# A change to a kernel

A Trainium2 kernel in raw Bass. Each change is traced through the code before it is run; then its result is given, and at the end why.

## The inputs

From the reference program:

~~~python
D_MODEL = 1024
BATCH = 1
SEQ = 512
DEPTH = 1
EPS = 1e-6
CONV_WIDTH = 4
N_BRANCHES = 3
GMLP_WIDTH = D_MODEL
GMLP_GROUPS = 8
GMLP_GROUP_DIM = GMLP_WIDTH // GMLP_GROUPS
GMLP_CHUNK = 128
LRU_WIDTH = D_MODEL
LRU_HEADS = 8
LRU_HEAD_DIM = LRU_WIDTH // LRU_HEADS
LRU_C = 8.0
SSD_WIDTH = D_MODEL
SSD_HEAD_DIM = 64
SSD_HEADS = SSD_WIDTH // SSD_HEAD_DIM
SSD_GROUPS = 4
SSD_HEADS_PER_GROUP = SSD_HEADS // SSD_GROUPS
SSD_STATE = 128
SSD_CHUNK = 128
SSD_CONV_DIM = SSD_WIDTH + 2 * SSD_GROUPS * SSD_STATE
MLP_HIDDEN = 4 * D_MODEL
GMLP_IN = 2 * GMLP_WIDTH
LRU_IN = 2 * LRU_WIDTH
SSD_IN = SSD_WIDTH + SSD_CONV_DIM + SSD_HEADS
GATE_IN = N_BRANCHES * D_MODEL
D_IN = GMLP_IN + LRU_IN + SSD_IN + GATE_IN
SPLIT_POINTS = (GMLP_IN,
                GMLP_IN + LRU_IN,
                GMLP_IN + LRU_IN + SSD_WIDTH,
                GMLP_IN + LRU_IN + SSD_WIDTH + SSD_CONV_DIM,
                GMLP_IN + LRU_IN + SSD_IN)
DEPTH_2 = 2
MEM_LEN = 256
D_FF = 2816
def setup_inputs(seed=0):
    out = dict(first_inputs(seed))
    for name, value in second_inputs(seed + 1).items():
        if name != "x":
            out[name + "_2"] = value
    return out
def setup_inputs(seed=0):
    import zlib
    import numpy as np
    out = dict(_drawn_inputs(seed))
    spreads = {}
    factors = {'lru_b_r': 5.982,
     'lru_b_i': 3.912,
     'ffn1_norm_2': 5.429,
     'mix_norm_2': 3.491,
     'conf_dw_b_2': 6.214,
     'conf_ln_g_2': 36.245,
     'conf_ln_b_2': 36.623,
     'xa_norm_2': 8.0,
     'mem_norm_2': 8.0,
     'ffn2_norm_2': 8.0,
     'final_norm_2': 32.283}
    for name, (base, spread) in spreads.items():
        noise = np.random.default_rng([zlib.crc32(name.encode()), seed]).standard_normal(out[name].shape)
        drawn = base * np.exp(spread * noise) if base else spread * noise
        out[name] = __import__('jax').numpy.asarray(drawn.astype(out[name].dtype))
    for name, factor in factors.items():
        out[name] = (out[name] * factor).astype(out[name].dtype)
    return out
~~~

## The kernel

This version passes the check below. Parts that the changes do not touch are left out, as marked.

~~~python
from contextlib import ExitStack
import numpy as np
import concourse.bass as bass
from concourse import mybir
P = 128
S = 512
D = 1024
KT = D // P
NB = S // P
MEM = 256
EPS = 1e-6
LN_EPS_2 = 1e-5
# ... lines 13 to 19 left out
IDX_SCALE = 0.0625
# ... lines 21 to 27 left out
BATCHES = [
# ... lines 29 to 36 left out
COL = {}
# ... lines 38 to 40 left out
        COL[_n] = _b * P + _r
# ... lines 42 to 83 left out
LANDED = []
# ... lines 85 to 108 left out
        self.sem, self.name, self.n = sem, name, 0
    def mark(self, *key):
        self.n += 1
        Signal.marks[self.name, key] = self.n
        return 1
    def at(self, *key):
        return Signal.marks.get((self.name, key), 1)
# ... lines 116 to 119 left out
def build_program(nc, A, out):
    names = [n for n, _, _ in PHASES]
    last_pair = TOTAL - 1
    with ExitStack() as ctx:
# ... lines 124 to 129 left out
        raw = sb("raw", [P, 2, KT, 256])
        w_hi = sb("w_hi", [P, 2, KT, P], F32R)
        w_lo = sb("w_lo", [P, 2, KT, P], F32R)
# ... lines 133 to 139 left out
        ident, ones, causal, rot, qcausal = (consts[:, i * P:(i + 1) * P] for i in range(5))
        inv_freq = consts[:, 5 * P:5 * P + 1]
        par = sb("par", [P, 4 * P])
        temps = sb("temps", [P, 6 * S])
        stat = sb("stat", [P, S])
        rstd = sb("rstd", [P, S])
        small = sb("small", [P, 256])
        size = 37 * S + 8
        arena = sb("arena", [P, size])
        def tmp(i, n=S):
            return temps[:, i * S:i * S + n]
        def at(off, *shape):
            n = int(np.prod(shape))
            assert off + n <= size, (off, shape, size)
            v = arena[:, off:off + n]
            if len(shape) == 1:
                return v
            dims = "abcd"[:len(shape)]
            return v.rearrange(f"p ({' '.join(dims)}) -> p {' '.join(dims)}", **dict(zip(dims[:-1], shape[:-1])))
        def col(name, i=0, rows=P):
            if isinstance(i, int):
                return par[0:rows, COL[name] + i:COL[name] + i + 1]
            return par[0:rows, bass.ds(i + COL[name], 1)]
        G = [ctx.enter_context(nc.psum_tensor(f"G{i}", [P, S], F32)) for i in range(4)]
        B = [ctx.enter_context(nc.psum_tensor(f"B{i}", [P, S], F32)) for i in range(4)] + G
        s_load = [sem("s_load0"), sem("s_load1")]
        s_whi, s_wlo = sem("s_weights_hi"), sem("s_weights_lo")
        s_mm, s_free = sem("s_panels_multiplied"), sem("s_pairs_evacuated")
        s_par_more = sem("s_more_params_in")
        s_ao, s_yh, s_yl = sem("s_evacuated_part"), sem("s_y_hi"), sem("s_y_lo")
        s_x = [sem(f"s_x_in{t}") for t in range(NB)]
        s_const, s_par, s_gw, s_gb, s_lw, s_sp, s_mem, s_pos, s_out = (sem("s_" + n) for n in (
# ... lines 172 to 174 left out
        norm_a, norm_v = signal("s_norm_act"), signal("s_norm_vector")
        turn_a, turn_v = signal("s_turned_out_act"), signal("s_turned_out_vector")
# ... lines 177 to 191 left out
        T = S
# ... lines 193 to 195 left out
        vt = arena[:, 16 * T:24 * T]
        v_tok = at(24 * T, NB, D)
        w_sp = at(32 * T, 8, P)
        w_spT = at(34 * T, 8, P)
        g_bc, b_bc, bs_bc = at(0, D), at(D, D), at(2 * D, D)
        x_in = at(8 * T, NB, D)
        xs = at(24 * T, NB, D)
        x_sums, x_rstd = small[:, 220:224], small[:, 224:228]
        h_gained = arena[:, 8 * T:16 * T]
        prow = at(16 * T, 4, P)
        lru_w = at(8 * T, 2, 8, P)
        xpad = [at(x * T, S + 3) for x in (32, 36)]
        lt = [at(x * T, T) for x in (24, 25, 22, 23, 26, 27, 28, 29, 12, 13, 14, 15, 30, 31)]
        lru_y = arena[:, 16 * T:24 * T]
        xbc = arena[:, 8 * T:24 * T]
        sst = stat[:, 0:384].rearrange("p (c n) -> p c n", c=NB)
        chunk_decay = stat[:, 384:448].rearrange("p (c h) -> p c h", c=NB)
        acs = rstd
        stk, dt_z, dt_abs, dt_exp, dt_relu, dt_log, dt_a, dt_b = (at((24 + i) * T, T) for i in range(8))
# ... lines 215 to 220 left out
        half_bias = small[:, 232:240]
# ... lines 222 to 229 left out
        mem_in = at(6 * T, 2, D)
# ... lines 231 to 238 left out
        w_tok = small[:, 128:144].rearrange("p (t h) -> p t h", h=4)
# ... lines 240 to 248 left out
        p_sums, p_inverse = small[:, 16:32], small[:, 32:48]
# ... lines 250 to 254 left out
        xv = at(33 * T, 2, D)
# ... lines 256 to 324 left out
        def load_x(eng, t):
            eng.dma_start(x_in[:, t, :], A["x"][0, t * P:(t + 1) * P, :]).then_inc(s_x[t], 16)
        def load_params(eng, b):
            r = 0
            for n, c in BATCHES[b]:
                v = A[n]
                if len(v.shape) > 1:
                    v = v.rearrange({2: "a b -> (a b)", 3: "a b c -> (a b c)"}[len(v.shape)])
                eng.dma_start(prow[r:r + c, b, :], v.rearrange("(r p) -> r p", p=P)).then_inc(s_par if b == 0 else s_par_more, 16)
                r += c
# ... lines 335 to 374 left out
        def _(sp):
            load_x(sp, 0)
            load_x(sp, 1)
            for name in names:
                def load(i, n, q, landed):
                    if not isinstance(n, int) or n >= 2:
# ... lines 381 to 386 stand in the diff
                sp.wait_ge(*((turn_v.sem, turn_v.at("out", t, 1)) if t % 2 else (turn_a.sem, turn_a.at("out", t, 1))))
                sp.dma_start(out[0, t * P:(t + 1) * P, :], v_out(t)).then_inc(s_out, 16)
            sp.wait_ge(s_out, 16 * NB)
        def ssd_pe(pe, take, turn, panel_of_gb):
            rows_in, rest_in = (0,), (1, 2, 3, 6, 7, 0)
            def row(hh):
# ... lines 393 to 456 left out
                        pe.wait_ge(conv_p.sem, conv_p.at("add", l, adds["conf", CONV_TAPS - 1, k]))
# ... lines 458 to 497 left out
        def cross_pe(pe, l, take, turn, half_query, part_of_output):
# ... lines 499 to 501 left out
            def scores(s):
# ... lines 503 to 509 left out
                m.then_inc(full.sem, full.mark("xs", l, s))
# ... lines 511 to 541 left out
        def _(pe):
# ... lines 543 to 570 left out
            def panel(k, bank, hi, lo, tiles, n, ready=None):
                m = None
                for kt in tiles:
                    if ready:
                        ready(k, kt)
                    for t, (a, b) in enumerate(((w_hi, hi), (w_hi, lo), (w_lo, hi))):
# ... lines 577 to 581 left out
            def pair(name, i, n, q, first, second, width, ready=None, after=None):
                if not isinstance(n, int) or n >= 2:
                    pe.wait_ge(s_free, n - 1)
                for k, (hi, lo) in enumerate((first, second)):
                    pe.wait_ge(s_wlo, 2 * n + (k + 1))
# ... lines 587 to 596 left out
            def norm_pe(r, n=S):
                bank = take(("norm", r), (norm_v, ("var", r)))
                pe.wait_ge(norm_v.sem, norm_v.at("summed", r, KT - 1))
                pe.matmul(bank[:, 0:n], ones, stat[:, 0:n], start=True, stop=True)\
# ... lines 601 to 606 left out
            def sums_after_first(r):
                return lambda i, k: norm_pe(r) if (i, k) == (0, 0) else None
            def y_ready(base, nk):
                def ready(k, kt):
                    if k == 0:
                        pe.wait_ge(s_yl, base - (nk - 1 - kt))
# ... lines 613 to 625 stand in the diff
                pe.wait_ge(norm_v.sem, norm_v.at("lo", 0, kt))
                for t, (a, b) in enumerate(((w_hi, n_hi), (w_hi, n_lo), (w_lo, n_hi))):
                    m = pe.matmul(G[0][0:16, :], a[:, 1, kt, 0:16], b[:, kt * S:(kt + 1) * S],
                                  start=(kt == 0 and t == 0), stop=(kt == KT - 1 and t == 2))
            m.then_inc(s_mm, 2)
# ... lines 631 to 636 stand in the diff
                    pe.matmul(bank[:, 0:64], ones[0:16, :], small[0:16, 32:96], start=True, stop=True)\
                      .then_inc(full.sem, full.mark("ends"))
                if (i, k) == (3, 0):
                    pe.wait_ge(ssd_a.sem, ssd_a.at("stk"))
                    turn(("sst",), [stk[:, c * P:(c + 1) * P] for c in range(NB)], (ssd_a, ("sst",)))
            gemm("v", normed, unroll=True, after=turn_x)
# ... lines 643 to 679 left out
            def half_kv(l, x):
                name, i, k, n = kv_panel(l, x // 2)
                if x % 2 == 0:
# ... lines 683 to 686 left out
                    pe.wait_ge(s_wlo, 2 * n + k + 1)
                hi, lo = normed_for(name)
                for kt in range(4 * (x % 2), 4 * (x % 2) + 4):
                    if x < 2:
                        pe.wait_ge(norm_v.sem, norm_v.at("mem_lo", l, kt))
                    for t, (a, b) in enumerate(((w_hi, hi), (w_hi, lo), (w_lo, hi))):
# ... lines 693 to 696 left out
            def half_query(l, x):
                i, k, n = x // 4, x % 4 // 2, P0[f"xq{l}"] + x // 4
                if x % 2 == 0:
# ... lines 700 to 703 left out
                    pe.wait_ge(s_wlo, 2 * n + k + 1)
# ... lines 705 to 713 left out
            def part_of_mixed(l, k, tiles):
                n = P0[f"mwo{l}"]
                if tiles[0] == 2:
                    pe.wait_ge(s_free, n)
                    pe.wait_ge(s_wlo, 2 * n + k + 1)
# ... lines 719 to 730 left out
            def part_of_output(l, k, tiles):
                n = P0[f"xo{l}"]
                if tiles[0] == 0:
                    pe.wait_ge(s_free, n)
                    pe.wait_ge(s_wlo, 2 * n + k + 1)
# ... lines 736 to 743 left out
            def panel_of_gb(p):
                i, k = p // 2, p % 2
                n = P0["gb"] + i
                if p == 0:
                    pe.wait_ge(lru_v.sem, lru_v.at("lo", KT - 1))
# ... lines 749 to 752 left out
                pe.wait_ge(s_wlo, 2 * n + k + 1)
# ... lines 754 to 757 left out
            def group_sums(g):
                bank = take(("zsum", g), (z_v, ("var", g)))
                for k in range(2):
                    pe.wait_ge(z_a.sem, z_a.at("square", g, k))
# ... lines 762 to 770 left out
            def both_sums(i, k):
                if (i, k) == (0, 0):
                    norm_pe(2)
                    bank = take(("norm", 4), (norm_v, ("var", 4)))
                    pe.wait_ge(norm_v.sem, norm_v.at("summed", 4, KT - 1))
                    pe.matmul(bank[:, :], ones, tmp(4), start=True, stop=True).then_inc(full.sem, full.mark("norm", 4))
# ... lines 777 to 784 left out
            def out_first_half(i, k):
                if (i, k) == (2, 1):
                    pe.wait_ge(norm_a.sem, norm_a.at("gained", 3))
# ... lines 788 to 851 left out
            pe.wait_ge(norm_v.sem, norm_v.at("summed", 14, KT - 1))
# ... lines 853 to 856 left out
            pe.wait_ge(norm_a.sem, norm_a.at("gained", KT - 1))
# ... lines 858 to 902 left out
                    act.wait_ge(conv_p.sem, conv_p.at("add", l, a - 4))
                ins = act.activation(tap_buffers[a % 4], src, ACT.Copy, scale=w)
            ins.then_inc(conv_a.sem, conv_a.mark("product", l, kind_, t, k))
        def mem_hi(act, l, j):
            act.activation(cut(normed_for(f"xk{l}")[0], j)[:, 0:MEM], cut(memn, j, MEM), ACT.Copy, scale=col("mem_norm_2", 8 * l + j))\
               .then_inc(norm_a.sem, norm_a.mark("mem_hi", l, j))
        def dsa_act(act, l, prep, product):
# ... lines 910 to 922 left out
            for i in range(-2, len(steps)):
                s, p = i + 2, kv_finished(i)
                if s < len(steps):
# ... lines 926 to 928 left out
                    act.activation(att_p(s)[:, 0:w], att_p(s)[:, 0:w], ACT.Exp, scale=-1.0, bias=small[:, s % 4:s % 4 + 1],
                                   accum_out=p_sums[:, c:c + 1]).then_inc(dsa_a.sem, dsa_a.mark("exp", l, s))
# ... lines 931 to 948 left out
                if i == short_step:
                    for k in range(2):
                        act.wait_ge(conv_p.sem, conv_p.at("short", l, k))
                        act.activation(cut(mixed_, 2 + k), tmp(2 + k), ACT.Copy).then_inc(conv_a.sem, conv_a.mark("hi", l, 2 + k))
                if i >= 11 and (i - 11) % 8 == 0:
                    out_hi(act, l, (i - 11) // 8)
                if i == root_step:
                    act.wait_ge(conv_v.sem, conv_v.at("stat", l, 1))
                    act.activation(stat[:, :], stat[:, :], ACT.Sqrt).then_inc(conv_a.sem, conv_a.mark("std", l))
# ... lines 958 to 963 left out
            for k in range(2):
                act.wait_ge(conv_a.sem, conv_a.at("y", l, k))
                act.activation(cut(mixed_, k), cv[k], ACT.Copy).then_inc(conv_a.sem, conv_a.mark("hi", l, k))
# ... lines 967 to 970 left out
        def out_hi(act, l, b):
            act.wait_ge(full.sem, full.at("ot", l, b))
            act.activation(block_of(inner_of(f"mwo{l}")[0], b), out_bank(l, b), ACT.Copy).then_inc(split_a.sem, split_a.mark("dsa", l, b))
        def cross_act(act, l, prep):
            for i in range(-2, len(cross_steps)):
# ... lines 976 to 981 left out
                if s < len(cross_steps):
# ... lines 983 to 985 left out
                    act.activation(xp[s % 2], B[BANK.get(("xs", l, s), 0)][:, 0:MEM], ACT.Exp, scale=1.0 / 16.0,
                                   bias=small[:, 152 + s % 2:153 + s % 2],
                                   accum_out=small[:, 154 + s % 2:155 + s % 2]).then_inc(xa_a.sem, xa_a.mark("exp", l, s))
# ... lines 989 to 1008 left out
        def _(act):
            chain = [0]
            def link(ins):
                chain[0] += 1
                ins.then_inc(s_act, 1)
                act.wait_ge(s_act, chain[0])
            def prep(n, q, landed, k):
                if isinstance(n, int) and n + 1 > last_pair:
                    return
                act.wait_ge(s_load[1 - q], landed)
                act.wait_ge(s_mm, 2 * n + (k + 1))
                act.activation(w_hi[:, k], raw[:, 1 - q, :, k * P:(k + 1) * P], ACT.Copy).then_inc(s_whi, 1)
# ... lines 1021 to 1033 left out
            def squared_relu(name, r=None):
                def body(i, n, q, landed):
                    def square(k):
# ... lines 1037 to 1040 left out
                        act.activation(cut(y_hi, 2 * i + k), tmp(2 * q + k), ACT.Square).then_inc(s_yh, 1)
# ... lines 1042 to 1051 left out
            def swiglu(name, r=None):
                def body(i, n, q, landed):
                    prep(n, q, landed, 0)
                    if name == "f1u00" and isinstance(i, int) and i == 0:
                        act.wait_ge(norm_v.sem, norm_v.at("var", 4))
                        act.activation(tmp(4), tmp(4), ACT.Sqrt).then_inc(norm_a.sem, norm_a.mark("std", 4))
# ... lines 1058 to 1064 left out
                    act.activation(cut(inner_of(name)[0], i), tmp(2 + q), ACT.Copy).then_inc(s_yh, 1)
# ... lines 1066 to 1073 left out
            def root(r, n=S):
                act.wait_ge(norm_v.sem, norm_v.at("var", r))
                act.activation(stat[:, 0:n], stat[:, 0:n], ACT.Sqrt).then_inc(norm_a.sem, norm_a.mark("std", r))
            def norm_tile(r, j, gain=None, g0=0):
                if gain:
                    act.activation(cut(norm_buffers(r)[0], j), cut(h, j), ACT.Copy, scale=col(gain, g0 + j))\
                       .then_inc(norm_a.sem, norm_a.mark("hi", r, j))
                if j >= 3:
                    act.wait_ge(norm_v.sem, norm_v.at("summed", r, j - 2))
                act.activation(tmp(j % 2) if j else stat[:, :], cut(h, j), ACT.Square)\
                   .then_inc(norm_a.sem, norm_a.mark("square", r, j))
# ... lines 1085 to 1094 left out
            def gained_square(j):
                if j >= 3:
                    act.wait_ge(norm_v.sem, norm_v.at("summed", 4, j - 2))
                act.activation(tmp(2 + j % 2) if j else tmp(4), cut(h, j), ACT.Square, scale=col("final_norm_g", j))\
                   .then_inc(norm_a.sem, norm_a.mark("square", 4, j))
            def gained(j):
                act.activation(cut(h_gained, j), cut(h, j), ACT.Copy, scale=col("final_norm_2", j))\
                   .then_inc(norm_a.sem, norm_a.mark("gained", j))
                if j == 5:
                    for t in range(NB):
                        act.wait_ge(full.sem, full.at("out", t, 0))
                        act.activation(v_out(t)[:, 0:S], B[BANK.get(("out", t, 0), 0)][:, :], ACT.Copy)\
                           .then_inc(turn_a.sem, turn_a.mark("out", t, 0))
# ... lines 1108 to 1137 stand in the diff
            act.activation(dt_exp[0:16, :], dt_abs[0:16, :], ACT.Exp, scale=-1.0).then_inc(ssd_a.sem, ssd_a.mark("exp"))
            act.wait_ge(s_sp, 32)
            act.activation(small[0:16, 178:179], small[0:16, 177:178], ACT.Exp).then_inc(ssd_a.sem, ssd_a.mark("a"))
            for i in range(4):
                n = P0["v"] + i
                for k in range(2):
                    prep(n, n % 2, LANDED[n + 1], k)
# ... lines 1145 to 1150 left out
                    if (i, k) == (2, 1):
                        act.wait_ge(ssd_v.sem, ssd_v.at("to_end"))
                        act.activation(stk[32:48, :], acs[0:16, :], ACT.Copy)
                        act.activation(stk[64:80, :], dt_b[0:16, :], ACT.Exp).then_inc(ssd_a.sem, ssd_a.mark("stk"))
                        act.activation(small[:, 16:24], par[:, COL["lru_lambda"]:COL["lru_lambda"] + 8], ACT.Abs)\
                           .then_inc(lru_a.sem, lru_a.mark("abs"))
                        act.wait_ge(lru_a.sem, lru_a.at("abs"))
                        act.activation(small[:, 16:24], small[:, 16:24], ACT.Exp, scale=-1.0)\
# ... lines 1159 to 1162 left out
                    if (i, k) == (3, 1):
                        act.wait_ge(full.sem, full.at("sst"))
                        act.activation(sst, B[BANK.get(("sst",), 0)][:, :].rearrange("p (c n) -> p c n", c=NB)[:, :, 0:96],
                                       ACT.Copy).then_inc(ssd_a.sem, ssd_a.mark("sst"))
            for i in range(4):
                n = P0["u"] + i
                for k in range(2):
                    prep(n, n % 2, LANDED[n + 1], k)
# ... lines 1171 to 1176 left out
                    if (i, k) in ((0, 1), (1, 0)):
                        for j in range(4 * i, 4 * i + 4):
                            act.wait_ge(full.sem, full.at("v", j))
                            act.activation(v_tok[:, :, j * P:(j + 1) * P],
                                           B[BANK.get(("v", j), 0)][:, :].rearrange("p (t f) -> p t f", t=NB),
                                           ACT.Copy).then_inc(gmlp_a.sem, gmlp_a.mark("v", j))
                    if (i, k) == (2, 0):
                        act.wait_ge(gmlp_v.sem, gmlp_v.at("var"))
                        act.activation(small[:, 0:4], small[:, 0:4], ACT.Sqrt).then_inc(gmlp_a.sem, gmlp_a.mark("std"))
            def mixed_hi(groups):
                for g in groups:
                    act.wait_ge(gmlp_v.sem, gmlp_v.at("y", g))
                    act.activation(cut(b_hi, g), tmp(4 + g % 2), ACT.Copy).then_inc(gmlp_a.sem, gmlp_a.mark("hi", g))
            mixed_hi((0, 1, 2))
            def lru_inputs(j):
# ... lines 1192 to 1197 left out
                act.activation(xpad[j % 2][:, 3:3 + S], G[2 * q][:, :], ACT.Copy).then_inc(lru_a.sem, lru_a.mark("x", j))
# ... lines 1199 to 1207 left out
            def lru_gates(jj):
# ... lines 1209 to 1219 left out
                act.activation(lt[7], lt[6], ACT.Sqrt).then_inc(lru_a.sem, lru_a.mark("sqrt", jj))
# ... lines 1221 to 1230 left out
            def lru_hi(j):
                act.wait_ge(lru_v.sem, lru_v.at("y", j))
                act.wait_ge(s_mm, 2 * P0["ga7"] + 2)
                act.activation(cut(b_hi, j), cut(lru_y, j), ACT.Copy).then_inc(lru_a.sem, lru_a.mark("hi", j))
# ... lines 1235 to 1241 left out
            for i in range(NPAIR["xbc"]):
# ... lines 1243 to 1256 left out
                for k in range(2):
                    j = 2 * i + k
                    act.wait_ge(xbc_v.sem, xbc_v.at("conv", j))
                    if j == 8:
                        act.wait_ge(lru_v.sem, lru_v.at("lo", KT - 1))
# ... lines 1262 to 1265 left out
            def after_panel_of_gb(p):
# ... lines 1267 to 1269 left out
                if k == 0:
# ... lines 1271 to 1273 left out
                    act.activation(tmp(5), G[0][:, :], ACT.Tanh, bias=half_bias[:, i:i + 1], scale=0.5).then_inc(s_ao, 1)
            ssd_act(act, link, after_panel_of_gb)
            def group_squares(g):
                for k in range(2):
# ... lines 1278 to 1281 left out
                    act.activation(tmp(k), cut(xbc, 2 * g + k), ACT.Square).then_inc(z_a.sem, z_a.mark("square", g, k))
            def group_root(g):
                act.wait_ge(z_v.sem, z_v.at("var", g))
                act.activation(stat[:, :], stat[:, :], ACT.Sqrt).then_inc(z_a.sem, z_a.mark("std", g))
            def group_norm(g):
                for k in range(2):
                    act.wait_ge(z_v.sem, z_v.at("y", 2 * g + k))
                    act.activation(cut(b_hi, 2 * g + k), tmp(4 + k), ACT.Copy).then_inc(z_a.sem, z_a.mark("hi", 2 * g + k))
# ... lines 1290 to 1329 left out
            def merged_hi(i, k, n):
                if k == 0:
                    act.wait_ge(split_v.sem, split_v.at("sum", 2 * i))
# ... lines 1333 to 1335 left out
                act.activation(cut(y_hi, j), cut(merged, j), ACT.Copy).then_inc(split_a.sem, split_a.mark("merged", j))
# ... lines 1337 to 1343 left out
            def memory(i, k, n):
                if (i, k) == (1, 0):
                    act.wait_ge(turn_v.sem, turn_v.at("mem", 6))
                    act.activation(temps[:, 0:KT * MEM], mem_t, ACT.Square).then_inc(norm_a.sem, norm_a.mark("square", 3))
# ... lines 1348 to 1353 left out
            for l in range(2):
# ... lines 1355 to 1368 left out
                for p, (name, i, k) in enumerate(mix):
# ... lines 1370 to 1392 left out
                    if p in index_heads:
                        b, heads = index_heads[p]
                        w = (b + 1) * P
                        for x in heads:
# ... lines 1397 to 1399 left out
                            act.activation(relus[x % 2][:, 0:w], B[BANK.get(("idx", l, b, x), 0)][:, 0:w], ACT.Relu,
                                           scale=IDX_SCALE).then_inc(dsa_a.sem, dsa_a.mark("idx", l, b, x))
# ... lines 1402 to 1414 left out
            act.wait_ge(norm_v.sem, norm_v.at("var", 14))
            act.activation(x_sums, x_sums, ACT.Sqrt).then_inc(norm_a.sem, norm_a.mark("std", 14))
# ... lines 1417 to 1535 left out
        def mem_lo(dve, l, j):
            hi, lo = normed_for(f"xk{l}")
            dve.wait_ge(norm_a.sem, norm_a.at("mem_hi", l, j))
# ... lines 1539 to 1612 left out
        def cross_dve(dve, link, l, lo_of, prep_lo, query):
            def maximum(s):
                m = small[:, 168 + s % 2:169 + s % 2]
                dve.wait_ge(full.sem, full.at("xs", l, s))
                link(dve.tensor_reduce(m, B[BANK.get(("xs", l, s), 0)][:, 0:MEM], AX.X, ALU.max))
# ... lines 1618 to 1640 left out
        def _(dve):
            count = {"n": 0, "more": 0}
            def link(ins):
                count["n"] += 1
                ins.then_inc(s_dve, 1)
                dve.wait_ge(s_dve, count["more"] + count["n"])
# ... lines 1647 to 1656 left out
            def prep_lo(n, q, k):
                if isinstance(n, int) and n + 1 > last_pair:
                    return
                dve.wait_ge(s_whi, 2 * n + (k + 3))
                dve.tensor_tensor(w_lo[:, k], raw[:, 1 - q, :, k * P:(k + 1) * P], w_hi[:, k].bitcast(F32), ALU.subtract)\
                   .then_inc(s_wlo, 1)
# ... lines 1663 to 1706 left out
            def norm_tile(r, j, gain=None, g0=0):
                if gain:
                    dve.wait_ge(norm_a.sem, norm_a.at("hi", r, j))
                    hi, lo = norm_buffers(r)
                    dve.scalar_tensor_tensor(cut(lo, j), cut(h, j), col(gain, g0 + j), cut(hi, j).bitcast(F32),
                                             ALU.mult, ALU.subtract).then_inc(norm_v.sem, norm_v.mark("lo", r, j))
                if j:
                    if j > 1:
                        dve.wait_ge(norm_v.sem, norm_v.at("summed", r, j - 1))
                    dve.wait_ge(norm_a.sem, norm_a.at("square", r, j))
                    dve.tensor_tensor(stat[:, :], stat[:, :], tmp(j % 2), ALU.add)\
                       .then_inc(norm_v.sem, norm_v.mark("summed", r, j))
            def norm_var(r, n=S):
                dve.wait_ge(full.sem, full.at("norm", r))
                dve.tensor_scalar(stat[:, 0:n], B[BANK.get(("norm", r), 0)][:, 0:n], 1.0 / D, EPS, ALU.mult, ALU.add)\
                   .then_inc(norm_v.sem, norm_v.mark("var", r))
            def norm_rstd(r, n=S, dst=rstd):
                dve.wait_ge(norm_a.sem, norm_a.at("std", r))
                link(dve.reciprocal(dst[:, 0:n], stat[:, 0:n]))
            def squared_relu(name, r=None):
                def body(i, n, q, landed):
# ... lines 1728 to 1735 left out
                    dve.wait_ge(s_wlo, 2 * n + 3)
# ... lines 1737 to 1754 left out
            def swiglu(name, r=None):
                def body(i, n, q, landed):
# ... lines 1757 to 1768 left out
                    dve.wait_ge(s_wlo, 2 * n + 3)
                    dve.tensor_tensor(tmp(q), G[2 * q][:, :], rstd[:, :], ALU.mult).then_inc(s_ao, 1)
                    if first:
                        prep_lo(n, q, 1)
# ... lines 1773 to 1777 left out
                    if not first:
                        prep_lo(n, q, 1)
# ... lines 1780 to 1787 left out
            def scale_by(r, scale, src_bank, eps, sig, var_key, std_sig, std_key, n=S):
                dve.tensor_scalar(stat[:, 0:n], src_bank[:, 0:n], scale, eps, ALU.mult, ALU.add)\
# ... lines 1790 to 1792 left out
            def gained_square(j):
                if j:
                    if j > 1:
                        dve.wait_ge(norm_v.sem, norm_v.at("summed", 4, j - 1))
                    dve.wait_ge(norm_a.sem, norm_a.at("square", 4, j))
                    dve.tensor_tensor(tmp(4), tmp(4), tmp(2 + j % 2), ALU.add).then_inc(norm_v.sem, norm_v.mark("summed", 4, j))
            def both_vars():
                dve.wait_ge(full.sem, full.at("norm", 4))
                dve.wait_ge(norm_v.sem, norm_v.at("var", 2))
                link(dve.tensor_scalar(rstd[:, :], stat[:, :], EPS, None, ALU.mult))
                dve.scalar_tensor_tensor(tmp(4), B[BANK.get(("norm", 4), 0)][:, :], 1.0 / D, rstd[:, :], ALU.mult, ALU.add)\
                   .then_inc(norm_v.sem, norm_v.mark("var", 4))
            def both_rstds():
                dve.wait_ge(norm_a.sem, norm_a.at("std", 4))
                link(dve.reciprocal(rstd[:, :], tmp(4)))
            def normed_h(j):
                dve.scalar_tensor_tensor(cut(h, j), cut(h, j), col("final_norm_g", j), stat[:, :], ALU.mult, ALU.mult)\
# ... lines 1810 to 1816 left out
                link(dve.tensor_scalar(dst, b, 1.0 / 17, None, ALU.mult))
            def log1p_terms(dst, b, first, last):
                for d in range(first, last - 1, -2):
                    link(dve.scalar_tensor_tensor(dst, dst, 1.0 / d, b, ALU.add, ALU.mult))
            def log1p(dst, e, a, b):
                log1p_ratio(e, a, b)
# ... lines 1823 to 1854 stand in the diff
            dve.wait_ge(s_mm, 2)
            dve.tensor_scalar(z, G[0][0:16, :], small[0:16, 176:177], None, ALU.add).then_inc(s_free, 1)
            dve.wait_ge(s_free, 1)
            dve.tensor_scalar(relu, z, 0.0, None, ALU.max).then_inc(ssd_v.sem, ssd_v.mark("z"))
            prep_lo(0, 0, 1)
            def raw_h(j):
                dve.wait_ge(full.sem, full.at("x", j))
                dve.tensor_copy(cut(h, j), B[BANK.get(("x", j), 0)][:, :]).then_inc(turn_v.sem, turn_v.mark("x", j))
            def step_sizes(at_):
# ... lines 1864 to 1871 left out
                if at_ == 3:
# ... lines 1873 to 1876 left out
                    link(dve.tensor_scalar(a, stk[0:16, :], small[0:16, 178:179], -1.0, ALU.mult, ALU.mult))
                if at_ == 4:
                    for c in range(NB):
                        cs = slice(c * P, (c + 1) * P)
                        ins = dve.tensor_tensor_scan(acs[0:16, cs], ones[0:16, :], a[:, cs], 0.0, ALU.mult, ALU.add)
                    link(ins)
                    ends = acs[0:16, P - 1:S:P]
                    dve.tensor_tensor(small[0:16, 32:96].rearrange("p (c h) -> p c h", c=NB),
                                      ident[0:16, None, 0:16].to_broadcast([16, NB, 16]),
                                      ends[:, :, None].to_broadcast([16, NB, 16]), ALU.mult).then_inc(ssd_v.sem, ssd_v.mark("ends"))
                    for c in range(NB):
                        ins = dve.tensor_scalar(b[:, c * P:(c + 1) * P], acs[0:16, c * P:(c + 1) * P],
# ... lines 1889 to 1894 stand in the diff
            def mixed_lo(g):
                dve.wait_ge(gmlp_a.sem, gmlp_a.at("hi", g))
                lo_of(cut(b_lo, g), tmp(4 + g % 2), cut(b_hi, g)).then_inc(gmlp_v.sem, gmlp_v.mark("lo", g))
            def mixed(groups):
                for g in groups:
                    dve.wait_ge(s_free, P0["u"] + g // 2 + 1)
                    if g >= 2:
# ... lines 1902 to 1913 left out
            def lru_rate():
                dve.wait_ge(lru_a.sem, lru_a.at("exp"))
                lam = par[:, COL["lru_lambda"]:COL["lru_lambda"] + 8]
                log1p(small[:, 40:48], small[:, 16:24], small[:, 48:56], small[:, 56:64])
                link(dve.tensor_scalar(small[:, 32:40], lam, -1.0, 0.0, ALU.mult, ALU.max))
                link(dve.scalar_tensor_tensor(small[:, 24:32], small[:, 40:48], 2.0, small[:, 32:40], ALU.mult, ALU.add))
                dve.tensor_scalar(small[:, 24:32], small[:, 24:32], 4.0, None, ALU.mult).then_inc(lru_v.sem, lru_v.mark("rate"))
            def gmlp_norm(at_):
# ... lines 1922 to 1933 left out
                if at_ == 3:
                    dve.wait_ge(gmlp_a.sem, gmlp_a.at("v", 7))
                    for t in range(NB):
                        s0 = 32 + 16 * t
                        for o in range(2):
                            ins = dve.bn_stats(small[:, s0 + 6 * o:s0 + 6 * o + 6], v_tok[:, t, o * S:(o + 1) * S])
                        link(ins)
                        link(dve.bn_aggr(small[:, s0 + 12:s0 + 14], small[:, s0:s0 + 12]))
                        ins = dve.tensor_scalar(small[:, t:t + 1], small[:, s0 + 13:s0 + 14], EPS, None, ALU.add)
                    ins.then_inc(gmlp_v.sem, gmlp_v.mark("var"))
                if at_ == 4:
                    dve.wait_ge(gmlp_a.sem, gmlp_a.at("std"))
                    dve.wait_ge(s_gb, 48)
                    link(dve.reciprocal(small[:, 4:8], small[:, 0:4]))
                if at_ in (4, 5):
                    for t in (2 * at_ - 8, 2 * at_ - 7):
                        link(dve.scalar_tensor_tensor(v_tok[:, t, :], v_tok[:, t, :], small[:, 44 + 16 * t:45 + 16 * t], g_bc,
# ... lines 1951 to 2085 left out
            for i in range(NPAIR["cmix"]):
                n = P0["cmix"] + i
                q = n % 2
                for k in range(2):
# ... lines 2090 to 2097 left out
                    else:
                        ins.then_inc(split_v.sem, split_v.mark("sum", j))
# ... lines 2100 to 2108 left out
            def memory(i, k):
                if (i, k) == (0, 1):
                    for j in range(0, KT, 2):
                        dve.wait_ge(full.sem, full.at("mem", j))
                        dve.tensor_copy(mem_t[:, j * MEM:(j + 2) * MEM], B[BANK.get(("mem", j), 0)][:, :])\
                           .then_inc(turn_v.sem, turn_v.mark("mem", j))
                if (i, k) == (1, 1):
                    dve.wait_ge(turn_v.sem, turn_v.at("mem", 6))
                    dve.wait_ge(norm_a.sem, norm_a.at("square", 3))
                    for half in (4 * MEM, 2 * MEM):
                        link(dve.tensor_tensor(temps[:, 0:half], temps[:, 0:half], temps[:, half:2 * half], ALU.add))
                    dve.tensor_tensor(stat[:, 0:MEM], temps[:, 0:MEM], temps[:, MEM:2 * MEM], ALU.add)\
                       .then_inc(norm_v.sem, norm_v.mark("summed", 3, KT - 1))
# ... lines 2122 to 2141 left out
            for l in range(2):
                def ffn(f, r):
                    for part in range(3):
                        swiglu(f"{f}u{l}{part}", None if part else r)
                        if (f, l, part) == ("f1", 0, 0):
                            dve.wait_ge(norm_v.sem, norm_v.at("xn", 2, KT - 1))
# ... lines 2148 to 2241 left out
            dve.tensor_scalar(x_sums, B[BANK.get(("norm", 14), 0)][:, 0:NB], 1.0 / D, EPS, ALU.mult, ALU.add)\
               .then_inc(norm_v.sem, norm_v.mark("var", 14))
            dve.wait_ge(norm_a.sem, norm_a.at("std", 14))
            dve.reciprocal(x_rstd, x_sums).then_inc(norm_v.sem, norm_v.mark("rstd", 14))
            dve.wait_ge(norm_v.sem, norm_v.at("rstd", 14))
            for t in range(NB):
                dve.wait_ge(turn_a.sem, turn_a.at("out", t, 0))
                dve.tensor_scalar(v_out(t)[:, 0:S], v_out(t)[:, 0:S], x_rstd[:, t:t + 1], None, ALU.mult)\
                   .then_inc(turn_v.sem, turn_v.mark("out", t, 0))
                if t % 2:
                    dve.wait_ge(full.sem, full.at("out", t, 1))
                    dve.tensor_scalar(v_out(t)[:, S:2 * S], B[BANK.get(("out", t, 1), 0)][:, :], x_rstd[:, t:t + 1], None, ALU.mult)\
                       .then_inc(turn_v.sem, turn_v.mark("out", t, 1))
        @block.gpsimd
        def _(pool):
            load_params(pool, 0)
            pool.dma_start(small[0:16, 176:177], A["ssd_dt_bias"].rearrange("o h -> h o")).then_inc(s_sp, 16)
            pool.dma_start(small[0:16, 177:178], A["ssd_a_log"].rearrange("o h -> h o")).then_inc(s_sp, 16)
            pool.dma_start(w_sp[:, :, :], A["gmlp_w_s"][0].rearrange("g t s -> t g s")).then_inc(s_gw, 16)
            for dst, src in ((g_bc, A["gmlp_ln_g"]), (b_bc, A["gmlp_ln_b"]),
                             (bs_bc, A["gmlp_b_s"].rearrange("o g t -> o (g t)"))):
                pool.dma_start(dst, src.to_broadcast([P, D])).then_inc(s_gb, 16)
# ... lines 2264 to 2284 left out
                        pool.wait_ge(conv_p.sem, conv_p.at("add", l, adds[kind_, t - 1, k]))
                    pool.tensor_tensor(acc, acc, tap_buffers[a % 4], ALU.add).then_inc(conv_p.sem, conv_p.mark("add", l, a))
                    if (kind_, t, k) == ("short", 2, 1):
                        for x in range(2):
                            pool.wait_ge(conv_p.sem, conv_p.at("add", l, adds["short", 2, x]))
                            pool.tensor_tensor(tmp(2 + x), tmp(2 + x), bg[x], ALU.mult)\
                                .then_inc(conv_p.sem, conv_p.mark("short", l, x))
def constants():
    i = np.arange(P)
    ident = np.eye(P, dtype=np.float32)
    ones = np.ones((P, P), np.float32)
# ... lines 2296 to 2328 left out
~~~

## The check

Each version is built for the chip and then run in the instruction-level simulator with its race detector on. The run must end, and the outputs must be finite and agree with the reference within bounds. A version can fail by a data race, a semaphore race, a deadlock, NaN or inf, wrong values, a read of memory that it has not written, or a refusal by the build. The simulator fills memory that was never written with NaN and refuses most reads of bytes that still belong to an earlier tile.

## Change 1, to the kernel above

~~~diff
--- before.py
+++ after.py
@@ -381,6 +381,9 @@
                         sp.wait_ge(s_wlo, 2 * n - 2)
                     for (ks, cs), src in source(name, i):
                         sp.dma_start(raw[:, q, ks, cs], src).then_inc(s_load[q], 16)
+                    if (name, i) == ("v", 0):
+                        for b in range(1, 4):
+                            load_params(sp, b)
                 loop_pairs(sp, name, load, unroll=P0[name] < 2)
             for t in range(NB):
                 sp.wait_ge(turn_v.sem, turn_v.at("out", t, 0))
@@ -613,13 +616,14 @@
                 return ready
             pe.wait_ge(s_const, 16)
             pe.wait_ge(s_par, 16 * len(BATCHES[0]))
-            pe.wait_ge(s_par_more, 16 * sum(len(b) for b in BATCHES[1:]))
-            for b in range(4):
+            def turn_params(b):
                 n = sum(c for _, c in BATCHES[b])
                 turn(("par", b), [prow[0:n, b, :]], (turn_v, ("par", b)))
-            pe.wait_ge(norm_v.sem, norm_v.at("xs", 2))
-            pe.wait_ge(norm_a.sem, norm_a.at("xs", 3))
+            turn_params(0)
             for j in range(KT):
+                if j % 4 == 0:
+                    pe.wait_ge(norm_v.sem, norm_v.at("xs", j // 4, 2))
+                    pe.wait_ge(norm_a.sem, norm_a.at("xs", j // 4, 3))
                 turn(("xs", j), [xs[:, t, j * P:(j + 1) * P] for t in range(NB)], (norm_v, ("lo", 0, j)))
             pe.wait_ge(s_wlo, 2)
             for kt in range(KT):
@@ -631,6 +635,10 @@
             def turn_x(i, k):
                 j = 2 * i + k
                 turn(("x", j), [x_in[:, t, j * P:(j + 1) * P] for t in range(NB)], (turn_v, ("x", j)))
+                if (i, k) == (0, 1):
+                    pe.wait_ge(s_par_more, 16 * sum(len(b) for b in BATCHES[1:]))
+                    for b in range(1, 4):
+                        turn_params(b)
                 if (i, k) == (2, 1):
                     pe.wait_ge(ssd_v.sem, ssd_v.at("ends"))
                     bank = take(("ends",), (ssd_a, ("ends",)))
@@ -1108,30 +1116,28 @@
             load_x(act, 2)
             load_x(act, 3)
             act.dma_start(consts[:, :], A["consts"]).then_inc(s_const, 16)
-            for b in range(1, 4):
-                load_params(act, b)
-            act.wait_ge(s_const, 16)
-            act.activation(small[:, 228:229], ones[:, 0:1], ACT.Sqrt)
-            for t in range(NB):
+            act.wait_ge(norm_v.sem, norm_v.at("one"))
+            act.activation(small[:, 228:229], small[:, 229:230], ACT.Sqrt)
+            for t in (2, 3):
                 act.wait_ge(s_x[t], 16)
-                if t >= 2:
-                    act.wait_ge(norm_a.sem, norm_a.at("square", 0, t - 2))
-                act.activation(temps[:, t % 2 * D:(t % 2 + 1) * D], x_in[:, t, :], ACT.Square, accum_out=x_sums[:, t:t + 1])\
-                   .then_inc(norm_a.sem, norm_a.mark("square", 0, t))
-                if t == 0:
-                    act.wait_ge(s_load[0], LANDED[0])
-                    act.activation(w_hi[:, 1, :, 0:16], raw[:, 0, :, 0:16], ACT.Copy).then_inc(s_whi, 2)
-            act.wait_ge(s_load[1], LANDED[1])
-            act.activation(w_hi[:, 0], raw[:, 1, :, 0:P], ACT.Copy).then_inc(s_whi, 1)
+                act.activation(temps[:, t % 2 * D:(t % 2 + 1) * D], x_in[:, t, :], ACT.Square, scale=1.0 / 32.0,
+                               accum_out=x_sums[:, t:t + 1]).then_inc(norm_a.sem, norm_a.mark("square", 0, t))
             act.wait_ge(norm_v.sem, norm_v.at("var", 0))
             act.activation(x_sums, x_sums, ACT.Sqrt).then_inc(norm_a.sem, norm_a.mark("std", 0))
             act.wait_ge(norm_v.sem, norm_v.at("rstd", 0))
-            act.activation(xs[:, 3, :], x_in[:, 3, :], ACT.Copy, scale=x_rstd[:, 3:4]).then_inc(norm_a.sem, norm_a.mark("xs", 3))
+            for o in range(2):
+                act.activation(xs[:, 3, o * S:(o + 1) * S], x_in[:, 3, o * S:(o + 1) * S], ACT.Copy, scale=x_rstd[:, 3:4])\
+                   .then_inc(norm_a.sem, norm_a.mark("xs", o, 3))
+            act.wait_ge(s_load[0], LANDED[0])
+            act.activation(w_hi[:, 1, :, 0:16], raw[:, 0, :, 0:16], ACT.Copy).then_inc(s_whi, 2)
             act.wait_ge(turn_v.sem, turn_v.at("par", 0))
             for j in range(KT):
                 act.wait_ge(full.sem, full.at("xs", j))
                 act.activation(cut(n_hi, j), B[BANK.get(("xs", j), 0)][:, :], ACT.Copy, scale=col("norm_mix_g", j))\
                    .then_inc(norm_a.sem, norm_a.mark("hi", 0, j))
+                if j == 3:
+                    act.wait_ge(s_load[1], LANDED[1])
+                    act.activation(w_hi[:, 0], raw[:, 1, :, 0:P], ACT.Copy).then_inc(s_whi, 1)
             prep(0, 0, LANDED[1], 1)
             act.wait_ge(ssd_v.sem, ssd_v.at("z"))
             link(act.activation(dt_abs[0:16, :], dt_z[0:16, :], ACT.Abs))
@@ -1823,32 +1829,43 @@
                 log1p_square(dst, e, a, b)
                 log1p_terms(dst, b, 15, 3)
                 link(dve.scalar_tensor_tensor(dst, dst, 1.0, a, ALU.add, ALU.mult))
-            dve.wait_ge(s_whi, 2)
-            dve.tensor_tensor(w_lo[:, 1, :, 0:16], raw[:, 0, :, 0:16], w_hi[:, 1, :, 0:16].bitcast(F32), ALU.subtract)\
-               .then_inc(s_wlo, 2)
-            for b in range(4):
+            dve.memset(small[:, 229:230], 1.0).then_inc(norm_v.sem, norm_v.mark("one"))
+            for t in range(2):
+                dve.wait_ge(s_x[t], 16)
+                s0 = 32 + 16 * t
+                for o in range(2):
+                    ins = dve.bn_stats(small[:, s0 + 6 * o:s0 + 6 * o + 6], x_in[:, t, o * S:(o + 1) * S])
+                link(ins)
+                link(dve.bn_aggr(small[:, s0 + 12:s0 + 14], small[:, s0:s0 + 12]))
+                ins = dve.scalar_tensor_tensor(x_sums[:, t:t + 1], small[:, s0 + 12:s0 + 13], small[:, s0 + 12:s0 + 13],
+                                               small[:, s0 + 13:s0 + 14], ALU.mult, ALU.add)
+            link(ins)
+            def params_out(b):
                 n = sum(c for _, c in BATCHES[b])
                 dve.wait_ge(full.sem, full.at("par", b))
                 dve.tensor_copy(par[:, b * P:b * P + n], B[BANK.get(("par", b), 0)][:, 0:n])\
                    .then_inc(turn_v.sem, turn_v.mark("par", b))
-            dve.wait_ge(turn_v.sem, turn_v.at("par", 3))
-            dve.tensor_tensor(par[:, COL["both_gains"]:COL["both_gains"] + KT], par[:, COL["final_norm_g"]:COL["final_norm_g"] + KT],
-                              par[:, COL["ffn1_norm_2"]:COL["ffn1_norm_2"] + KT], ALU.mult)\
-               .then_inc(turn_v.sem, turn_v.mark("both_gains"))
             dve.wait_ge(norm_a.sem, norm_a.at("square", 0, NB - 1))
-            dve.tensor_scalar(x_sums, x_sums, 1.0 / D, EPS, ALU.mult, ALU.add).then_inc(norm_v.sem, norm_v.mark("var", 0))
+            dve.tensor_scalar(x_sums, x_sums, EPS, None, ALU.add).then_inc(norm_v.sem, norm_v.mark("var", 0))
             dve.wait_ge(norm_a.sem, norm_a.at("std", 0))
             dve.reciprocal(x_rstd, x_sums).then_inc(norm_v.sem, norm_v.mark("rstd", 0))
             dve.wait_ge(norm_v.sem, norm_v.at("rstd", 0))
-            for t in range(3):
-                dve.tensor_scalar(xs[:, t, :], x_in[:, t, :], x_rstd[:, t:t + 1], None, ALU.mult)\
-                   .then_inc(norm_v.sem, norm_v.mark("xs", t))
-            prep_lo(0, 0, 0)
+            for o in range(2):
+                for t in range(3):
+                    dve.tensor_scalar(xs[:, t, o * S:(o + 1) * S], x_in[:, t, o * S:(o + 1) * S], x_rstd[:, t:t + 1], None, ALU.mult)\
+                       .then_inc(norm_v.sem, norm_v.mark("xs", o, t))
+            params_out(0)
+            dve.wait_ge(turn_v.sem, turn_v.at("par", 0))
+            dve.wait_ge(s_whi, 2)
+            dve.tensor_tensor(w_lo[:, 1, :, 0:16], raw[:, 0, :, 0:16], w_hi[:, 1, :, 0:16].bitcast(F32), ALU.subtract)\
+               .then_inc(s_wlo, 2)
             for j in range(KT):
                 dve.wait_ge(norm_a.sem, norm_a.at("hi", 0, j))
                 dve.scalar_tensor_tensor(cut(n_lo, j), B[BANK.get(("xs", j), 0)][:, :], col("norm_mix_g", j),
                                          cut(n_hi, j).bitcast(F32), ALU.mult, ALU.subtract)\
                    .then_inc(norm_v.sem, norm_v.mark("lo", 0, j))
+                if j == 4:
+                    prep_lo(0, 0, 0)
             z, relu, e, acc, a, b = (x[0:16, :] for x in (dt_z, dt_relu, dt_exp, dt_log, dt_a, dt_b))
             link(dve.memset(stk, 0.0))
             dve.wait_ge(s_sp, 32)
@@ -1889,6 +1906,14 @@
                                                 acs[0:16, (c + 1) * P - 1:(c + 1) * P], -1.0, ALU.subtract, ALU.mult)
                     ins.then_inc(ssd_v.sem, ssd_v.mark("to_end"))
             def beside_v(p):
+                if p == 2:
+                    for b in range(1, 4):
+                        params_out(b)
+                    dve.wait_ge(turn_v.sem, turn_v.at("par", 3))
+                    dve.tensor_tensor(par[:, COL["both_gains"]:COL["both_gains"] + KT],
+                                      par[:, COL["final_norm_g"]:COL["final_norm_g"] + KT],
+                                      par[:, COL["ffn1_norm_2"]:COL["ffn1_norm_2"] + KT], ALU.mult)\
+                       .then_inc(turn_v.sem, turn_v.mark("both_gains"))
                 raw_h(p)
                 step_sizes(p)
             only_prep("v", beside_v)
~~~

### Trace

1. Hunks in order.
- SP: `load_params(sp, b)` for b = 1..3 after the raw load of ("v", 0). It writes `prow[:, 1..3, :]` and increments `s_par_more`.
- PE head: only batch 0 is turned first. The xs turns wait on `("xs", o, 2)` and `("xs", o, 3)` by half.
- PE `turn_x`: at (0, 1) it waits for `s_par_more` and turns par 1..3.
- ACT: parameter loads removed, Sqrt reads `small[:, 229:230]`, squares only for t = 2, 3 with scale 1/32, xs 3 in halves, the two w_hi splits moved.
- DVE: memset of column 229, bn_stats for t = 0, 1, `params_out`, xs in halves, the w_lo splits moved.
- DVE `beside_v`: par 1..3 and `both_gains` at p == 2.

2. Does column 229 collide? `x_rstd` is 224:228, the Sqrt output is 228, and `half_bias` is 232:240. The memset marks "one", and ACT waits on `norm_v.at("one")`. It is written before it is read.

3. Statistics. For t = 0, s0 = 32: bn_stats fills 32:38 and 38:44, and bn_aggr writes 44:46. For t = 1 the ranges are 48:60 and 60:62. `link` separates stats, aggr and combination. The combination is mean*mean + var, the mean square. ACT's scale 1/32 squares to 1/1024 = 1/D, so columns 2 and 3 hold the same quantity. The new `tensor_scalar` adds only EPS, so the values agree. DVE links the last write of column 1 and waits for square(0, 3), and ACT's own count of marks puts square(0, 2) before it. ACT's Sqrt waits on "var". Nothing is open here.

4. Temporaries and keys. t = 2 writes `temps[:, 0:1024]` and t = 3 writes 1024:2048, which are disjoint, so the removed t - 2 wait has no printed work left. The new xs keys match: DVE marks (0,0),(0,1),(0,2),(1,0),(1,1),(1,2), and PE at j = 0 waits for (0,2), at j = 4 for (1,2). ACT marks (0,3) and (1,3). j = 0..3 reads columns 0..511, the first half; j = 4..7 reads the second.

5. Can the moved splits deadlock? ACT raises `s_whi` by 2 before the hi loop, and DVE waits for 2. After j = 3 ACT raises it to 3, and DVE's `prep_lo(0, 0, 0)` after j = 4 waits for 0 + 0 + 3 = 3. `s_wlo` goes to 2 and then 3. PE waits for 2 after the xs turns. Its bank release for each xs needs lo(0, j), which needs hi(0, j), and ACT stops at j = 3 only for `s_load[1]`, which SP fills unprompted. `prep_lo(0, 0, 0)` writes `w_lo[:, 0]` while the step-size product reads `w_lo[:, 1]`. No cycle appears.

6. Order of the turned parameters. PE issues x0, x1, par1, par2, par3, x2. DVE consumes raw_h(0), raw_h(1), then at p == 2 params 1, 2, 3 and raw_h(2). These match, so a rotation of banks does not cross. `both_gains` waits for par 3. The `lru_lambda` read by ACT at (2, 1) follows `ssd_v.at("to_end")`, set in DVE's step 4, after p == 2, so it is ordered.

7. What else lives where `prow` lives between load and turn? `prow = at(16 * T, 4, P)` covers 4 * 128 = 512 = T words: 16T to 17T. `vt = arena[:, 16 * T:24 * T]`, so `cut(vt, 0)` is 16T to 17T, exactly the bytes of all four prow batches. Earlier, PE turned all batches before the first xs turn, so prow was dead before any v panel existed. Now batches 1..3 stay live into phase v.

8. When is the first tile of vt written? The v gemm produces panel (i, k) as feature tile 2i + k. The u phase has ACT copying `("v", j)` turned banks into `v_tok` from (0, 1) on, with all of 0..3 there, so vt must be filled in phase v. DVE runs `only_prep("v", beside_v)`, so evacuation falls to ACT, in lines 1145 to 1150. Those lines are left out.

9. First trips with numbers. The step-size product raises `s_mm` to 2. v pair 0 has n = 1 if P0["v"] is 1, which `unroll=P0[name] < 2` and the first phase's single pair suggest. Panel 0 ends with `s_mm` = 3. ACT's `prep(1, 1, ..., 0)` waits for `s_mm >= 3`, then comes the hidden evacuation of panel 0, whose natural target is 16T to 17T. PE meanwhile turns x0, multiplies panel 1 (24 matmuls), turns x1, and only then waits on `s_par_more` and reads `prow[0:n, 1..3, :]`.

10. Is there an ordering line between ACT's write and PE's prow read? The printed ACT code in the v loop waits for `s_load`, `s_mm`, and at (2, 1) `ssd_v`. No hunk adds a wait on `("par", b)` to ACT before that loop; the only one is `turn_v.at("par", 0)`. An `s_mm` value of 3 or even 4 precedes the turns at (0, 1), since these come in `after`, behind the panel's own increment. Different engines share no order without a semaphore.

11. Could v tile 0 be held back until the turns finish? That would need an old wait in the hidden lines on something after the new turns. The old kernel had no reason for one, as prow was already dead. On the usual schedule the write also comes first, since panel 1 takes a whole panel's time. Partitions 0..n-1 of prow would then hold v values, so later gains would be wrong as well.

12. Remaining places. x_in at 8T:16T is untouched by v, and xs at 24T is dead before `memset(stk)`, since lo(0, 7) implies the turns are over. The removed `s_const` wait on ACT served only the `ones` operand, now replaced.

13. Weighing: statistics, splits and bank order hold. The lifetime of prow now reaches over the first write of vt, with no semaphore between ACT's evacuation and PE's late read. The race detector should report that before any value is compared; wrong values rank second. The residual doubt is the unseen evacuation target.

Verdict before the run: it fails with a data race (chance of passing: 10 in 100).

### Result

The version failed with a data race.

~~~text
RaceCondition: Single-core race (core 0)
READ(arena) without proper synchronization with prior op WRITE(arena) which is Activation instruction #25, but this READ is only synchronized with Activation instructions through #20.
Prior Instruction I-16769 : ACT Activation wait:S[s_panels_multiplied]>=3 out=[dt.float32@arena_set+8192:[[18952, 128], [1, 512]]] in=[dt.float32@G2_set:[[512, 128], [1, 512]], 0, 1, 0] func=ActivationFunctionType.Gelu_apprx_tanh 
Current Instruction I-2680 :  PE Matmult wait:S[s_norm_vector]>=16 out=[dt.float32@B3_set:[[512, 128], [1, 120]]] in=[dt.float32@consts_set:[[641, 120], [1, 120]], dt.float32@arena_set+8320:[[18952, 120], [1, 128]]] start_tensor_calc=True stop_tensor_calc=True is_transpose=True tile_size=(128, 128) tile_position=(0, 0)  update:S[s_bank_full]++1
~~~

## Trying a fix

Steps 7 to 11 found it: offset 8192 is 16T, `vt` tile 0; the PE read at 8320 is `prow` batch 1. ACT waits for PE only up to `s_panels_multiplied` 3. Moving `prow` to tile 7 keeps the late turns and reuses an existing wait.

~~~diff
--- before.py
+++ after.py
@@ -203,5 +203,5 @@
         x_sums, x_rstd = small[:, 220:224], small[:, 224:228]
         h_gained = arena[:, 8 * T:16 * T]
-        prow = at(16 * T, 4, P)
+        prow = at(23 * T, 4, P)
         lru_w = at(8 * T, 2, 8, P)
         xpad = [at(x * T, S + 3) for x in (32, 36)]
~~~

At 23T, 512 words end exactly at 24T, below `xs`. ACT likely fills tile 7 only after panel (3, 1), whose `s_mm` increment PE issues after every parameter turn, and PE had already waited for the loads. Left-out early users of 23T or of parameter columns that now arrive late are the risk; the bank order should hold. That makes a pass likely, not certain. Chance of passing: 77 in 100.

The patched version passed the check.

The run confirms that the reported pair is gone and no second fault follows; the patched version was not run on a chip. The patch cures the fault: the late turns stay, and no wait is added. That ACT fills tile 7 behind an existing wait was a guess at left-out evacuation lines; the pass agrees with it but does not isolate it. It gives up no printed overlap.

## Why change 1 failed

The rule that decides the case is in the Trainium skill's architecture overview: engines run in parallel and only semaphores order them. In the first kernel PE turned all four batches before any v panel, so ACT's wait on that panel's increment also ordered its write behind those reads. A chip could be harmed too: nothing printed holds the Gelu back while PE multiplies panel 1, so gelu values would likely be turned into `par` (not run on a chip).

The trace in hindsight. Steps 7 to 10 decided it. Step 10's list of ACT's printed waits in the v loop leaves out `lru_a.at("abs")` at (2, 1) and `full.at("sst")` at (3, 1), both too late to hold back the first write. Steps 8 and 9 rested on left-out evacuation lines and on an inference that P0["v"] is 1; the message agrees with both. In the patched version `prow` lies on tile 7 of `vt`. PE waits for `s_par_more` before the late turns, so an ACT write that waits for a later panel is behind the DMA as well.

To carry over. When a change moves the last read of a buffer to a later phase, list every view of the arena that covers its words. Then check that each write to those words is ordered either before the buffer is loaded or after the moved read, directly or through a chain of waits.
